# A change to a kernel

A Trainium2 kernel in raw Bass. Each change is traced through the code before it is run; then its result is given, and at the end why.

## The inputs

From the reference program:

~~~python
D_MODEL = 1024
BATCH = 1
SEQ = 512
DEPTH = 1
N_MEM = 256
Q_BLOCK = 128
RMS_EPS = 1e-6
NEG_INF = -1e30
ROPE_THETA = 10000.0
POS_OFFSET_MAX = 1024
DIFF_HEADS = 8
DIFF_HALF_DIM = 32
DIFF_V_DIM = 2 * DIFF_HALF_DIM
DIFF_QK_WIDTH = DIFF_HEADS * 2 * DIFF_HALF_DIM
DIFF_WIDTH = DIFF_HEADS * DIFF_V_DIM
MLA_HEADS = 8
MLA_Q_RANK = 256
MLA_KV_RANK = 128
MLA_NOPE_DIM = 64
MLA_ROPE_DIM = 32
MLA_QK_DIM = MLA_NOPE_DIM + MLA_ROPE_DIM
MLA_V_DIM = 64
MLA_WIDTH = MLA_HEADS * MLA_V_DIM
MIX_WIDTH = DIFF_WIDTH + MLA_WIDTH
IN_SPLITS = (DIFF_QK_WIDTH,
             2 * DIFF_QK_WIDTH,
             2 * DIFF_QK_WIDTH + DIFF_WIDTH,
             2 * DIFF_QK_WIDTH + DIFF_WIDTH + MLA_Q_RANK,
             2 * DIFF_QK_WIDTH + DIFF_WIDTH + MLA_Q_RANK + MLA_KV_RANK)
IN_PROJ_WIDTH = IN_SPLITS[-1] + MLA_ROPE_DIM
MEM_HEADS = 4
MEM_HEAD_DIM = 128
MEM_WIDTH = MEM_HEADS * MEM_HEAD_DIM
N_GROUPS = 4
EXPERTS_PER_GROUP = 8
N_EXPERTS = N_GROUPS * EXPERTS_PER_GROUP
def setup_inputs(seed=0):
    out = dict(first_inputs(seed))
    for name, value in second_inputs(seed + 1).items():
        if name != "x":
            out[name + "_2"] = value
    return out
def setup_inputs(seed=0):
    import zlib
    import numpy as np
    out = dict(_drawn_inputs(seed))
    spreads = {}
    factors = {'diff_lambda_q2': 3.245,
     'diff_lambda_k2': 7.009,
     'norm_cross_g': 8.0,
     'norm_mem_g': 5.101,
     'b_group_router': 5.846,
     'b_expert_router': 3.158,
     'ln_mix_2': 3.029,
     'ln_ffn_2': 2.937,
     'ln_mem_2': 8.0,
     'gdn_norm_2': 5.245,
     'swa_sinks_2': 35.524,
     'ln_kv_2': 8.0}
    for name, (base, spread) in spreads.items():
        noise = np.random.default_rng([zlib.crc32(name.encode()), seed]).standard_normal(out[name].shape)
        drawn = base * np.exp(spread * noise) if base else spread * noise
        out[name] = jnp.asarray(drawn.astype(out[name].dtype))
    for name, factor in factors.items():
        out[name] = (out[name] * factor).astype(out[name].dtype)
    return out
~~~

## The kernel

This version passes the check below. Parts that the changes do not touch are left out, as marked.

~~~python
import math
from collections import defaultdict
from contextlib import ExitStack
import concourse.bass as bass
import numpy as np
from concourse import mybir
F32 = mybir.dt.float32
F32R = mybir.dt.float32r
I32 = mybir.dt.int32
U32 = mybir.dt.uint32
ALU = mybir.AluOpType
ACT = mybir.ActivationFunctionType
AX_X = mybir.AxisListType.X
P = 128
S = 512
D = 1024
KT = D // P
QT = S // P
# ... lines 19 to 25 left out
N_GROUPS, PER_GROUP = 4, 8
N_EXPERTS = N_GROUPS * PER_GROUP
EXPERT_FF = 256
SLOTS = 64
NB_MAX = -(-(2 * S + N_EXPERTS * (SLOTS - 1)) // SLOTS)
SLOT_BITS = SLOTS.bit_length() - 1
N_STATIC = N_EXPERTS - 1
N_MORE = NB_MAX - N_STATIC
RING_X = 16
MEM2_ORDER = (2, 3, 6, 7, 0, 1, 4, 5)
X_AT = 24
ROW_W = D + 4
LAMBDA_INIT = 0.8 - 0.6 * math.exp(0.0)
GDN_HEADS, GDN_D = 6, 128
# ... lines 40 to 42 left out
D_FF = 2816
# ... lines 44 to 49 left out
CONST = {}
_w = 0
for _n, _k in (("ident", P), ("upper", P), ("lower", P), ("incl", P), ("causal", P), ("prev", P),
               ("ones", P), ("perm_mla", P), ("perm_swa", P), ("first_level", P),
               ("levels", 7 * P), ("iota", 56), ("cols", 8), ("band1", 23), ("band2", 14)):
# ... lines 55 to 64 stand in the diff
LISTS_W = _w
VEC = {}
_w = 0
for _n, _k in (("norm_mix", KT), ("norm_cross", KT), ("norm_mem", KT), ("norm_ffn", KT), ("ln_mem", KT),
# ... lines 69 to 82 left out
    for _p, _n in enumerate(FF_PARTS):
# ... lines 84 to 92 left out
class Events:
# ... lines 94 to 100 left out
    def done(self, ins, name, label=None, by=1):
        ins.then_inc(self.sem(name), by)
        self.count[name] = self.count.get(name, 0) + by
        if label is not None:
            self.seen[name, label] = self.count[name]
    def wait(self, eng, name, value):
        if self.waited.get((id(eng), name), 0) < value:
            eng.wait_ge(self.sem(name), value)
            self.waited[id(eng), name] = value
    def need(self, eng, name, label):
        self.wait(eng, name, self.plan[name, label])
    def step(self, eng, ins, name, label=None):
        self.done(ins, name, label)
        self.wait(eng, name, self.count[name])
def program(nc, a, plan):
    with ExitStack() as ctx:
        ev = Events(nc, ctx, plan)
        done, need, step = ev.done, ev.need, ev.step
# ... lines 119 to 125 left out
        X, _ = place("x", [P, KT, S], F32)
        AR, ar_at = place("split_acts", [P, 32, S], F32R)
        AF, _ = place("split_acts_as_f32", [P, 32, S], F32, ar_at)
        WRAW, w_at = place("w_raw", [P, RING, 1024], F32)
        WH, _ = place("w_high", [P, SPLIT, 1024], F32R)
        WL, _ = place("w_low", [P, SPLIT, 1024], F32R)
        W_PLACES, _ = place("w_places", [P, RING + 2 * SPLIT, 1024], F32, w_at)
        H, h_at = place("h", [P, 8, S], F32)
        HR, _ = place("h_as_split", [P, 8, S], F32R, h_at)
        R_TILE = H[:, 7, :]
        SC, sc_at = place("scratch", [P, 2, S], F32)
        SCI, _ = place("scratch_as_int", [P, 2, S], I32, sc_at)
        G, g_at = place("g", [P, 24, S], F32)
        GR, _ = place("g_as_split", [P, 24, S], F32R, g_at)
        GI, _ = place("g_as_int", [P, 24, S], I32, g_at)
        CB, _ = place("consts", [P, CONST_W], F32)
        VB, _ = place("vectors", [P, VEC_W], F32)
        ROOTS, _ = place("roots", [P, 64], F32)
        LB, _ = place("lists", [P, LISTS_W], F32)
        COL, col_at = place("columns", [P, 96], F32)
        COLI, _ = place("columns_as_int", [P, 96], I32, col_at)
        COLU, _ = place("columns_as_uint", [P, 96], U32, col_at)
        pairs = [ctx.enter_context(nc.psum_tensor(f"ps_pair{i}", [P, 2, 512], F32)) for i in range(2)]
        ps_t = [ctx.enter_context(nc.psum_tensor(f"ps_turn{i}", [P, 512], F32)) for i in range(2)]
        ps_o, ps_m = (ctx.enter_context(nc.psum_tensor(n, [P, 512], F32)) for n in ("ps_out", "ps_shared"))
        ps_lin, ps_s = ([q[:, i, :] for i in range(2)] for q in pairs)
        def const(name, rows=P):
            o, w = CONST[name]
            return CB[0:rows, o:o + w]
        def col(i, rows=slice(0, P)):
            o = CONST["cols"][0] + i
            return CB[rows, o:o + 1]
        def vec(name, i=0, n=1, rows=slice(0, P)):
            o = VEC[name][0] + i
# ... lines 160 to 166 stand in the diff
        evacuated = [ctx.enter_context(nc.semaphore(f"evacuated{i}")) for i in range(BANKS)]
        def wait_evac(eng, t):
            eng.wait_ge(evacuated[t % BANKS], t // BANKS + 1)
# ... lines 170 to 299 left out
        class Norm:
            def __init__(self, name, kt, width, src, gain, dst, high, low, wait_src, wait_dst=None, scale=1.0 / D,
# ... lines 302 to 341 left out
            def scalar_squares(self, act):
                w = self.width
                ev.wait(act, "ld_const", 16)
# ... lines 345 to 531 left out
        def scaled(dest, by=None, waits=None):
# ... lines 533 to 549 left out
        class Transposes:
# ... lines 551 to 554 left out
            def tensor(self, pe):
                if self.wait_first:
                    self.wait_first(pe)
                for g, (blocks, _, waits) in enumerate(self.groups):
# ... lines 559 to 564 left out
                    for b, (src, at_) in enumerate(blocks):
                        rows = src.shape[0]
# ... lines 567 to 579 left out
        class Attention:
# ... lines 581 to 692 left out
            def pe_scores(self, pe, n):
# ... lines 694 to 696 left out
                for j, (h, i, r) in enumerate(members):
# ... lines 698 to 700 left out
                    done(pe.matmul(self.member(self.bank(m), j, w), lhs, rhs, start=True, stop=True,
                                   skip_group_check=True), "att_pe", ("scores", m, j))
# ... lines 703 to 945 left out
        class Angles:
            def __init__(self, name, pos, inv, sign, cos, sin, wait, scratch):
                self.name, self.pos, self.inv, self.sign, self.scratch = name, pos, inv, sign, scratch
                self.cos, self.sin, self.wait = cos, sin, wait
# ... lines 950 to 964 left out
            def angles(self, dve):
                st = lambda ins, label=None: step(dve, ins, "angle_dve", label)
                self.wait(dve)
# ... lines 968 to 1001 left out
        class Rope:
            def __init__(self, name, tiles, rows, perm, cos, sin, waits):
# ... lines 1004 to 1018 left out
            def vector(self, dve):
                r = slice(0, self.rows)
                need(dve, "angle_act", (self.angles, True))
                for k, x in enumerate(self.tiles):
# ... lines 1023 to 1031 left out
                    ev.wait(dve, "rope_dve", here)
# ... lines 1033 to 1081 left out
        def in_waits(dve, j):
            n = IN_ORDER[j]
            if 10 <= n < 12:
                dve.wait_ge(ev.sem("turn_pe"), plan["turn_pe", diff_v[n - 10].t0])
# ... lines 1086 to 1098 left out
        def causal_pv(v, heads_per_tile=2):
            def pv(h):
                rows = slice(64 * (h % 2), 64 * (h % 2) + 64)
# ... lines 1102 to 1223 left out
        class DiffNorm:
# ... lines 1225 to 1242 left out
            def totals(self, dve):
                dve.wait_ge(ev.sem("att_act"), plan["att_act", ("out", diff.o0 + 3)])
# ... lines 1245 to 1314 left out
        n_mem.sq = n_mem.total = H[:, 0:4, :].rearrange("p k s -> p (k s)")
# ... lines 1316 to 1346 left out
        n_mem2.sq = n_mem2.total = H[:, 0:4, :].rearrange("p k s -> p (k s)")
# ... lines 1348 to 1351 left out
        wide_gi = GI[:, :, :].rearrange("p k s -> p (k s)")
        GU32, _ = place("g_as_uint", [P, 24, S], U32, g_at)
        wide_gu = GU32[:, :, :].rearrange("p k s -> p (k s)")
        ROWS = wide_g[:, 4 * S:4 * S + QT * ROW_W].rearrange("p (i w) -> p i w", w=ROW_W)
        XB_AT = 4 * S + QT * ROW_W
        XB = wide_g[:, XB_AT:XB_AT + 2 * ROW_W].rearrange("p (q w) -> p q w", w=ROW_W)
# ... lines 1358 to 1367 stand in the diff
        SEL2 = G[:, 1, 192:224].rearrange("p (t c) -> p t c", c=8)
        EXPS = G[:, 1, 224:244].rearrange("p (t c) -> p t c", c=5)
        G1 = G[:, 1, 256:272].rearrange("p (t c) -> p t c", c=4)
        PICK = [G[:, 1, 288 + 32 * q:320 + 32 * q].rearrange("p (t c) -> p t c", c=8) for q in range(2)]
        few = lambda i: G[:, 1, 352 + 4 * i:356 + 4 * i].unsqueeze(2)
# ... lines 1373 to 1378 left out
        DEST, FBLK, FROW = (G[:, 3, 256 + 8 * k:264 + 8 * k] for k in range(3))
        DESTI, DBLK, DROW = (GI[:, 3, 280 + 8 * k:288 + 8 * k] for k in range(3))
        OF_ROW = AF[:, 28, :].rearrange("p (c r) -> p c r", r=SLOTS)
        OF_BLK = AF[:, 29, 0:8 * NB_MAX].rearrange("p (c b) -> p c b", b=NB_MAX)
# ... lines 1383 to 1385 left out
        RSTD = ROWS[:, :, D:D + 1]
        turn_banks = (ps_t[0], ps_t[1], ps_s[0], ps_s[1])
        ps_logits, ps_ranks = ps_o, ps_m
        def listed(name):
            o, w = LISTS[name]
            return LB[:, o:o + w]
# ... lines 1392 to 1401 stand in the diff
                    (listed("extra_slot"), N_EXPERTS, -float(SLOTS), float(SLOTS * (N_EXPERTS - 1)))):
                done(dve.tensor_scalar(out, const("iota")[:, 0:n], times, plus, ALU.mult, ALU.add), "route_dve", "lists")
            need(dve, "route_dve", "lists")
        def router_gain(dve):
            load_waits(dve, "router", "vec")
            step(dve, dve.tensor_tensor(RW, RW, vec("norm_ffn", 0, KT).unsqueeze(2).to_broadcast([P, KT, 36]),
# ... lines 1408 to 1445 left out
        def ranks_tensor(pe):
# ... lines 1447 to 1450 left out
            for j in range(1, QT):
                pe.matmul(rank(32 * j, 128), const("ones"), BOTH[:, 0:128 - 32 * j], start=False, stop=(j == QT - 1),
                          skip_group_check=True)
            for j in range(QT):
                last = pe.matmul(rank(128, 160), const("ones"), BOTH[:, 32 * j:32 * j + 32], start=(j == 0),
                                 stop=(j == QT - 1), skip_group_check=True)
            done(last, "route_pe", "ranks")
# ... lines 1458 to 1467 stand in the diff
            done(act.activation(EXPS, EXPS, ACT.Exp), "route_act", "exp")
            act.activation(ROOTS[:, 63:64], col(C_EPS), ACT.Silu)
        def router_vector(dve):
            st = lambda ins, label=None: step(dve, ins, "route_dve", label)
            ts, tt = dve.tensor_scalar, dve.tensor_tensor
            wide = lambda f, n: f.to_broadcast([P, QT, n])
# ... lines 1474 to 1519 left out
            st(dve.tensor_reduce(DEST, HOT.rearrange("p t k e -> p (t k) e"), AX_X, ALU.add))
            st(dve.tensor_copy(DESTI, DEST))
            st(ts(DROW, DESTI, SLOTS - 1, None, ALU.bitwise_and))
            st(ts(DBLK, DESTI, SLOT_BITS, None, ALU.arith_shift_right))
            st(dve.tensor_copy(FROW, DROW))
            st(dve.tensor_copy(FBLK, DBLK))
# ... lines 1526 to 1538 stand in the diff
            st(ts(BLK_E, G[0:1, 3, 384:384 + N_MORE], float(N_EXPERTS - 1), None, ALU.min))
# ... lines 1540 to 1546 stand in the diff
                                        op1=ALU.mult))
            st(dve.reciprocal(WTS[:, :, 0:1], few(1)))
            st(tt(WTS[:, :, 1:2], WTS[:, :, 0:1], EXPS[:, :, 4:5], ALU.mult), "weights")
        memo_beside = defaultdict(list)
        for at_, stage in zip((0, 2, 4), n_mem2.steps()):
            memo_beside[at_].append(stage)
# ... lines 1553 to 1559 left out
        msem = lambda n: ctx.enter_context(nc.semaphore(n))
        x_load = [msem(f"x_load{s}") for s in range(RING_X)]
        extra_load = [msem(f"extra_load{p}") for p in range(3)]
        mem2_done, mem2_taken = msem("mem2_done"), msem("mem2_taken")
        piece_done, extra_free = msem("piece_done"), msem("extra_free")
        x_rows = [msem(f"x_rows{q}") for q in range(2)]
        x_scaled, x_turned, x_ready = (msem(n) for n in ("x_scaled", "x_turned", "x_ready"))
        m_silu, m_hidden, h_turned, h_taken, y_taken = (msem(n) for n in ("m_silu", "m_hidden", "h_turned", "h_taken",
                                                                          "y_taken"))
        pe_go, x_go = msem("pe_go"), msem("x_go")
# ... lines 1570 to 1577 stand in the diff
              for q in range(2)]
        SG = [G[high_rows, 2 + q, 0:256] for q in range(2)]
        HID = [G[high_rows, 2 + q, 256:512] for q in range(2)]
        YB = SC
# ... lines 1582 to 1591 left out
        macros = []
# ... lines 1593 to 1604 left out
        for kind, b in macros:
# ... lines 1606 to 1617 left out
        def wait_place(sp, r, extras=None):
# ... lines 1619 to 1627 left out
            elif queue[r - RING_X][0] is None:
                sp.wait_ge(extra_free, 3 * extras + queue[r - RING_X][1] + 1)
            else:
                sp.wait_ge(piece_done, served[queue[r - RING_X]])
        def load_piece(sp, r, extras=None):
            b, p = queue[r]
            wait_place(sp, r, extras)
# ... lines 1635 to 1640 left out
        def load_extra(sp, r0):
# ... lines 1642 to 1644 left out
            with sp.Fori(0, cnt) as j:
                e = sp.value_load(BLK_E[:, bass.ds(j, 1)], min_val=0, max_val=N_EXPERTS - 1)
                for p in range(3):
                    sp.wait_ge(extra_free, 3 * j + p + 1)
                    sp.dma_start(halves_of((r0 + p) % RING_X),
# ... lines 1650 to 1660 stand in the diff
                if r == place_of[None, 0]:
# ... lines 1662 to 1667 stand in the diff
                sp.wait_ge(piece_done, place_free(FIRST_RAW + t % RING // 2))
                load_tile(sp, t)
        def splits_free(act):
            for s in range(FIRST_SPLIT, FIRST_SPLIT + SPLIT):
                act.wait_ge(piece_done, place_free(s))
        def gate_up(pe, x, half, out, piece):
            for k in range(KT):
                w = piece(k // 4)
                xs = x[:, k, half * SLOTS:(half + 1) * SLOTS]
                at_ = 512 * (k % 4)
                pe.matmul(out[rows, 0:256], xs, w[:, at_:at_ + 256], start=(k == 0), stop=(k == KT - 1),
                          skip_group_check=True)
# ... lines 1680 to 1683 left out
        def down(pe, h, out, piece):
            w = piece(2)
            for k in range(2):
                for n in range(2):
                    last = pe.matmul(out[n * SLOTS:(n + 1) * SLOTS, :], h[:, k * SLOTS:(k + 1) * SLOTS],
                                     w[:, k * 1024 + n * 512:k * 1024 + n * 512 + 512], start=(k == 0), stop=(k == 1),
                                     skip_group_check=True)
# ... lines 1691 to 1694 left out
        def mem2_product(pe, i, k0, k1):
# ... lines 1696 to 1700 left out
            for k in range(k0, k1):
                if i == 0:
                    need(pe, "norm_dve", ("mem2", "h", k))
                at_ = 1024 * (i % 2) + k * P
# ... lines 1705 to 1716 left out
        def mem2_turn(pe, l):
# ... lines 1718 to 1722 left out
            for t in range(2):
                for c in range(2):
                    at_ = (2 * t + c) * P
# ... lines 1726 to 1753 left out
        def turn_x(pe, q):
# ... lines 1755 to 1758 left out
            for k in range(KT):
                at_ = (k % 4) * P
                last = pe.transpose(ps_t[k // 4][:, at_ + n.start:at_ + n.stop], XB[n, q % 2, k * P:(k + 1) * P],
                                    ident[n, n])
            last.then_inc(x_turned, 1)
        XTE, X_PAIRS = XT[(X_AT // 2 + 1) % 2], -(-N_STATIC // 2)
# ... lines 1765 to 1776 left out
        def moe_tensor(pe):
# ... lines 1778 to 1781 left out
            pe.sem_inc(extra_free, 3)
            turn_x(pe, 0)
            for kind, b in macros:
# ... lines 1785 to 1797 left out
                elif kind == "down":
                    pe.wait_ge(h_taken, b + 1)
                    if b >= 2:
                        pe.wait_ge(y_taken, b - 1)
                    if b == X_AT:
                        pe.wait_ge(e_taken, extras + 1)
# ... lines 1804 to 1810 left out
                else:
                    extras = n_extra(pe)
                    pe.wait_ge(x_ready, X_AT // 2 + 1)
                    pe.wait_ge(y_taken, X_AT - 1)
                    with pe.Fori(0, extras) as j:
                        pe.wait_ge(e_scaled, j + 1)
                        pe.sem_inc(pe_go, 1)
# ... lines 1818 to 1826 left out
                        pe.wait_ge(e_hidden, j + 1)
                        pe.sem_inc(pe_go, 1)
                        turn_hidden(pe, HID[0], ps_gu[0]).then_inc(e_h_turned, 1)
                        pe.wait_ge(e_h_taken, j + 1)
                        pe.wait_ge(e_taken, j + 1)
                        pe.wait_ge(extra_load[2], 16 * j + 16)
                        for p, last in down(pe, HT[:, 0, :], ps_y[0], lambda p: piece_at(None, p)):
# ... lines 1834 to 1840 stand in the diff
                    act.activation(SG[b % 2], ps_gu[b % 2][rows, 0:256], ACT.Silu).then_inc(m_silu, 1)
                elif kind == "turn":
                    act.wait_ge(h_turned, b + 1)
                    act.copy(HT[:, b % 2, :], ps_gu[b % 2][:, 256:384]).then_inc(h_taken, 1)
# ... lines 1845 to 1875 stand in the diff
        def x_pair_scale(dve, q):
            dve.wait_ge(x_rows[q % 2], 16 * (q // 2 + 1))
            scale_rows(dve, XB[0:min(P, (N_STATIC - 2 * q) * SLOTS), q % 2, :]).then_inc(x_scaled, 1)
        def x_pair_take(dve, q):
            dve.wait_ge(x_turned, q + 1)
            n = min(P, (N_STATIC - 2 * q) * SLOTS)
# ... lines 1882 to 1886 left out
        def moe_vector(dve):
            x_pair_scale(dve, 0)
            x_pair_take(dve, 0)
            for kind, b in macros:
# ... lines 1891 to 1899 left out
                elif kind == "extra":
                    extras = n_extra(dve)
                    with dve.Fori(0, extras) as j:
                        dve.wait_ge(e_rows, 16 * j + 16)
                        scale_rows(dve, XE).then_inc(e_scaled, 1)
                        dve.wait_ge(e_turned, j + 1)
                        dve.tensor_tensor(XTE[:, :, 0:SLOTS], ps_t[0][:, :].rearrange("p (k t) -> p k t", t=SLOTS),
                                          gain_of(0, KT, SLOTS), ALU.mult).then_inc(e_ready, 1)
                        dve.wait_ge(e_silu, j + 1)
# ... lines 1909 to 1944 stand in the diff
                done(pool.tensor_tensor(YG(i, 0), ROWS[:, i, 0:D], FINAL_ROW, ALU.mult), "comb_pool", ("gained", i))
            need(pool, "roots_act", "final1")
            for k in range(KT):
                need(pool, *n_mix0.ready(k))
                pool.wait_ge(ba_done, QT)
                step(pool, pool.tensor_tensor(X[:, k, :], X[:, k, :], R_FINAL1, ALU.mult), "final1_pool")
# ... lines 1951 to 1956 stand in the diff
        fl.append(On(tensor=moe_tensor, scalar=moe_scalar, vector=moe_vector, gpsimd=moe_gpsimd))
        fl += [On(scalar=splits_free), Prime(MEMO_END), Prime(MEMO_END + 1)]
        banks_of = lambda i: ps_t if i % 2 else ps_s
        ba_done = msem("ba_done")
# ... lines 1961 to 1979 left out
        def combine_tensor(pe):
            need(pe, "row_act", 1)
            pe.wait_ge(h_taken, N_STATIC)
            pe.wait_ge(y_taken, N_STATIC)
# ... lines 1984 to 2019 left out
        def combine_vector(dve):
            st = lambda ins, label=None: step(dve, ins, "comb_dve", label)
            st(dve.tensor_tensor(GAIN_MIX0, vec("norm_final", 0, KT), vec("ln_mix0", 0, KT), ALU.mult), "gain")
            ev.wait(dve, "ld_ba", 32)
            for t in range(2):
                st(dve.tensor_tensor(WBA[:, t], WBA[:, t], GAIN_MIX0.unsqueeze(2).to_broadcast([P, KT, GDN_HEADS]),
# ... lines 2026 to 2032 stand in the diff
            n_mix0.vector(dve)
            r1, r12, ss2 = ROOTS[:, 0:4], ROOTS[:, 4:8], ROOTS[:, 36:40]
            need(dve, "comb_act", "std1")
# ... lines 2036 to 2072 left out
        wide = lambda c_, n=GDN_HEADS: c_.unsqueeze(1).to_broadcast([P, n, P])
# ... lines 2074 to 2106 left out
        def gates_vector(dve):
            st = lambda ins, label=None: step(dve, ins, "gate_dve", label)
            ts, tt = dve.tensor_scalar, dve.tensor_tensor
# ... lines 2110 to 2175 left out
        tokens = lambda c: slice(c * P, (c + 1) * P)
# ... lines 2177 to 2216 left out
        turned_sem = {"k": msem("keys_turned"), "q": msem("queries_turned")}
        diagonal_added = msem("diagonal_added")
# ... lines 2219 to 2254 left out
        def products(c, free):
# ... lines 2256 to 2283 left out
            def gpsimd(pool):
                need(pool, "c_dve", ("R", c, 0, 0))
                masked(pool, c, 1)
                pool.tensor_tensor(INT[c], INT[c], wide(ident), ALU.add).then_inc(diagonal_added, 1)
# ... lines 2288 to 2509 left out
        def out0_feed(k0, k1, cs, src, waits, label):
            at_ = lambda f, k: f[:, k0 + k:k1 + k, cs]
# ... lines 2512 to 2634 left out
        def swiglu(l, n, following, hidden_hi, hidden_lo, beside=None):
            for p, width in enumerate(FF_PARTS):
                name = f"gu{l}{p}"
                def take_act(act, j, t, out, name=name, width=width, p=p):
# ... lines 2639 to 2642 left out
                    else:
                        if i == 0 and p:
                            wait_products(act, f"down{l}{p - 1}")
# ... lines 2646 to 2679 left out
        angles_s = Angles("swa", GI[:, 16, :], col(C_INV_SWA), col(C_SIGN_SWA), cos_s, sin_s,
                          lambda e: load_waits(e, "pos2"), (g(18), g(19), GI[:, 19, :]))
        swa_angles = {0: [On(vector=angles_s.angles)], 6: [On(vector=angles_s.signed)]}
        for n, at_ in ((0, 1), (1, 7)):
# ... lines 2684 to 2690 left out
        raw_copied, raw_swapped, swap_signed, rope_joined = (msem(n) for n in ("raw_copied", "raw_swapped",
                                                                               "swap_signed", "rope_joined"))
        tables_made = msem("tables_made")
# ... lines 2694 to 2733 left out
        def window_mask(dve):
            need(dve, "norm_pe", ("kv", "sum"))
            dve.tensor_scalar(MINUS_SINKS, vec("sinks", 0, SWA_HEADS), -1.0, None, ALU.mult).then_inc(tables_made, 1)
            dve.tensor_copy(SINK_PAIRS.rearrange("p (h a) -> p h a", a=2),
                            vec("sinks", 0, SWA_HEADS).unsqueeze(2).to_broadcast([P, SWA_HEADS, 2])).then_inc(tables_made, 1)
# ... lines 2739 to 2752 left out
        pair_scored, pair_exped, pair_turned, pair_copied, pair_summed, pair_high, pair_low = (
            msem(n) for n in ("pair_scored", "pair_exped", "pair_turned", "pair_copied", "pair_summed", "pair_high",
                              "pair_low"))
        pair_columns, pair_top, pair_probs = (msem(n) for n in ("pair_columns", "pair_top", "pair_probs"))
# ... lines 2757 to 2759 left out
        columns_at, _n = {}, 0
# ... lines 2761 to 2770 left out
        class HeadPairs:
            def group(self, n):
                return (*HEAD_PAIRS[n // 2], n % 2)
            def rows(self, r):
# ... lines 2775 to 2781 left out
            def cols(self, n, at_, r=None, a_=None):
# ... lines 2783 to 2808 left out
            def pe_scores(self, pe, n):
                kind, c, half = self.group(n)
# ... lines 2811 to 2814 left out
                for a_ in range(2):
                    i = 2 * half + a_
                    for r in range(2):
# ... lines 2818 to 2822 left out
                        pe.matmul(self.score(r, a_), q, keys, start=True, stop=True,
                                  skip_group_check=True).then_inc(pair_scored, 1)
            def dve_max(self, dve, n):
                kind, c, half = self.group(n)
# ... lines 2827 to 2834 left out
                for r in range(2):
                    dve.wait_ge(pair_scored, 4 * n + 3 + r)
                    for a_ in range(2):
                        part, h = self.score(r, a_), 2 * c + r
                        dve.tensor_tensor_reduce(out=part, in0=WINDOW[:, 2 * half + a_, :], in1=part,
                                                 scale=-(SWA_DH ** -0.5), scalar=MINUS_SINKS[:, h:h + 1], op0=ALU.add,
                                                 op1=ALU.min, accum_out=self.cols(n, 0, r, a_)).then_inc(pair_columns, 1)
                dve.wait_ge(pair_columns, columns_at["least", n])
                dve.tensor_tensor(self.cols(n, 24), top, SINK_PAIRS[:, 4 * c:4 * c + 4], ALU.add).then_inc(pair_top, 1)
            def act_exp(self, act, n):
# ... lines 2845 to 2850 left out
                for r in range(2):
                    for a_ in range(2):
                        act.activation(self.prob(n, r, a_), self.score(r, a_), ACT.Exp, bias=self.cols(n, 0, r, a_),
                                       scale=-1.0 if kind == "window" else MEM_DH2 ** -0.5,
                                       accum_out=self.cols(n, 8, r, a_)).then_inc(pair_exped, 1)
            def dve_probs(self, dve, n):
                total, inverse = self.cols(n, 8), self.cols(n, 16)
                dve.wait_ge(pair_exped, 4 * n + 4)
                if self.group(n)[0] == "window":
                    dve.tensor_tensor(total, total, self.cols(n, 24), ALU.add).then_inc(pair_columns, 1)
# ... lines 2861 to 2869 left out
            def pe_turn(self, pe, n):
                for r in range(2):
# ... lines 2872 to 2876 left out
                    for a_ in range(2):
                        for b in range(2):
                            at_ = P * self.slot(n, a_, b)
# ... lines 2880 to 2887 left out
            def pe_values(self, pe, n):
                kind, c, half = self.group(n)
# ... lines 2890 to 2898 left out
                for block, a_, width, slot, first, last_ in parts:
                    for r in range(2):
# ... lines 2901 to 2903 left out
                        last = pe.matmul(ps_o[self.rows(r), q0:q0 + width * P], v,
                                         self.turned(n, r)[:, slot * P:(slot + width) * P], start=first, stop=last_,
                                         skip_group_check=True)
# ... lines 2907 to 2956 left out
        def _(sp):
# ... lines 2958 to 2971 left out
            need(sp, "route_dve", "rstd")
            for i in range(QT):
                need(sp, "rows_act", ("copy", 1, i))
                done(sp.dma_start(rows_h[i * P:(i + 1) * P, :], ROWS[:, i, :]), "st_rows", by=16)
            for t in range(2):
# ... lines 2977 to 2984 stand in the diff
                need(sp, "norm_dve", ("final", "h", k))
                done(sp.dma_start(a["out"][:, k, :], X[:, k, :]), "st_out", by=16)
            ev.wait(sp, "st_out", 16 * KT)
        @block.gpsimd
        def _(pool):
            done(pool.dma_start(GI[:, 16, :], a["pos"].partition_broadcast(P)), "ld_pos", by=16)
            done(pool.dma_start(COLI[:, 40:44], a["pos_col"]), "ld_posc", by=16)
# ... lines 2992 to 2999 stand in the diff
            done(pool.dma_start(raw1, a["mem2_t"]), "ld_mem2", by=16)
            moe_gpsimd(pool)
            for stage in chunk_steps:
                stage.gpsimd(pool)
            need(pool, "c_act", ("square", QT - 1, 1))
            done(pool.dma_start(GI[:, 16, :], a["pos2"].partition_broadcast(P)), "ld_pos2", by=16)
# ... lines 3006 to 3026 left out
def _constants():
# ... lines 3028 to 3040 left out
    cols = np.zeros((P, 8), np.float64)
    r = (q - 64) % 32
    cols[:, C_INV_MLA] = np.where((q >= 64) & (q < 96), 10000.0 ** (-(2.0 * (r % 16)) / 32), 0)
    cols[:, C_SIGN_MLA] = np.where(r < 16, -1, 1)
    e = q % 64
    cols[:, C_INV_SWA] = np.where(e < 16, 500000.0 ** (-(2.0 * (e % 8)) / 16), 0)
# ... lines 3047 to 3052 stand in the diff
    return np.ascontiguousarray(np.concatenate([np.asarray(c[n], np.float32) for n in CONST], axis=1))
def _vectors(i):
    col = lambda v: v.reshape(-1, P).T
    row = lambda v: np.broadcast_to(v.reshape(1, -1), (P, v.size))
    few = lambda v: np.concatenate([v.reshape(-1, 1), np.zeros((P - v.size, 1), v.dtype)])
    v = {"norm_mix": col(i["norm_mix_g"]), "norm_cross": col(i["norm_cross_g"]), "norm_mem": col(i["norm_mem_g"]),
# ... lines 3059 to 3070 left out
def _arrays(i):
# ... lines 3072 to 3099 left out
    for l in range(2):
        a[f"w_out{l}"] = _tiles(i["w_out_2"][l], _blocks(KT))
        at = 0
        for p, n in enumerate(FF_PARTS):
            gate, up = _blocks(n, P, at * P), _blocks(n, P, D_FF + at * P)
# ... lines 3105 to 3125 left out
~~~

## The check

Each version is built for the chip and then run in the instruction-level simulator with its race detector on. The run must end, and the outputs must be finite and agree with the reference within bounds. A version can fail by a data race, a semaphore race, a deadlock, NaN or inf, wrong values, a read of memory that it has not written, or a refusal by the build. The simulator fills memory that was never written with NaN and refuses most reads of bytes that still belong to an earlier tile.

## Change 1, to the kernel above

~~~diff
--- before.py
+++ after.py
@@ -55,10 +55,10 @@
     CONST[_n] = (_w, _k)
     _w += _k
 CONST_W = _w
-C_INV_MLA, C_SIGN_MLA, C_INV_SWA, C_SIGN_SWA, C_TOKEN, C_EPS = range(6)
+C_INV_MLA, C_SIGN_MLA, C_INV_SWA, C_SIGN_SWA, C_TOKEN, C_EPS, C_FIRST, C_SECOND = range(8)
 LISTS = {}
 _w = 0
-for _n, _k in (("rows", SLOTS), ("blocks", NB_MAX), ("tokens", QT), ("down4", N_GROUPS), ("down8", PER_GROUP),
+for _n, _k in (("rows", SLOTS), ("blocks", NB_MAX), ("tokens", 2 * QT), ("down4", N_GROUPS), ("down8", PER_GROUP),
                ("first_slot", N_EXPERTS), ("extra_slot", N_EXPERTS)):
     LISTS[_n] = (_w, _k)
     _w += _k
@@ -160,7 +160,7 @@
             return VB[rows, o:o + n]
         ident = const("ident")
         rows_h = nc.dram_tensor("rows_h", [S, ROW_W], F32).ap()
-        rows_y = nc.dram_tensor("rows_y", [NB_MAX * SLOTS, D], F32).ap()
+        rows_y = nc.dram_tensor("rows_y", [2 * S, D], F32).ap()
         w_loaded = [ctx.enter_context(nc.semaphore(f"w_loaded{i}")) for i in range(RING)]
         high_ready, low_ready, tile_done = (ctx.enter_context(nc.semaphore(n))
                                             for n in ("high_ready", "low_ready", "tile_done"))
@@ -1358,10 +1358,12 @@
         KEEP = XB_AT + 2 * ROW_W
         HT = wide_g[:, KEEP:KEEP + 2 * P].rearrange("p (q c) -> p q c", c=P)
         KEEP += 2 * P
-        IDS, YIDX, ID_X = wide_gi[:, KEEP:KEEP + 33], wide_gu[:, KEEP + 33:KEEP + 41], wide_gi[0:SLOTS, KEEP + 41:KEEP + 42]
+        IDS, ID_X, ID_Y = wide_gi[:, KEEP:KEEP + 33], wide_gi[0:SLOTS, KEEP + 41:KEEP + 42], wide_gu[:, KEEP + 42:KEEP + 43]
         BLK_E, N_BLK = wide_gi[0:1, KEEP + 48:KEEP + 48 + N_MORE], wide_gi[0:1, KEEP + 66:KEEP + 67]
         WTS = wide_g[:, KEEP + 72:KEEP + 80].rearrange("p (t k) -> p t k", k=2)
         XE = wide_g[0:SLOTS, KEEP + 80:KEEP + 80 + ROW_W]
+        HALF_ROWS = wide_gu[:, KEEP + 80 + ROW_W:KEEP + 80 + ROW_W + NB_MAX]
+        OF_SLOT = GI[:, 3, 304:304 + NB_MAX]
         RW = G[:, 0, 0:KT * 36].rearrange("p (k c) -> p k c", c=36)
         LG = G[:, 1, 0:QT * 36].rearrange("p (t c) -> p t c", c=36)
         SEL = G[:, 1, 160:192].rearrange("p (t c) -> p t c", c=8)
@@ -1392,10 +1394,12 @@
         def make_lists(dve):
             even, odd = -(-N_STATIC // 2), N_STATIC // 2
             blocks = listed("blocks")
+            by_choice = listed("tokens").rearrange("p (t k) -> p t k", k=2)
             for out, n, times, plus in (
                     (listed("rows")[:, 0:56], 56, 1.0, 0.0), (listed("rows")[:, 56:SLOTS], SLOTS - 56, 1.0, 56.0),
                     (blocks[:, 0:even], even, 2.0, 0.0), (blocks[:, even:NB_MAX - odd], N_MORE, 1.0, float(N_STATIC)),
-                    (blocks[:, NB_MAX - odd:], odd, 2.0, 1.0), (listed("tokens"), QT, float(P), col(C_TOKEN)),
+                    (blocks[:, NB_MAX - odd:], odd, 2.0, 1.0),
+                    (by_choice[:, :, 0], QT, 2.0 * P, col(C_FIRST)), (by_choice[:, :, 1], QT, 2.0 * P, col(C_SECOND)),
                     (listed("down4"), N_GROUPS, -1.0, float(N_GROUPS)),
                     (listed("down8"), PER_GROUP, -1.0, float(PER_GROUP)),
                     (listed("first_slot"), N_EXPERTS, float(SLOTS), 0.0),
@@ -1458,10 +1462,9 @@
         def ids_tensor(pe):
             need(pe, "route_dve", "places")
             for c in range(2 * QT):
-                pe.matmul(ps_ranks[0:SLOTS, 256:289], OF_ROW[:, c, :], OF_BLK[:, c, 0:33], start=(c == 0),
-                          stop=(c == 2 * QT - 1), skip_group_check=True)
-                last = pe.matmul(ps_ranks[SLOTS:P, 256:271], OF_ROW[:, c, :], OF_BLK[:, c, 33:48], start=(c == 0),
-                                 stop=(c == 2 * QT - 1), skip_group_check=True)
+                for half in (slice(0, SLOTS), slice(SLOTS, P)):
+                    last = pe.matmul(ps_ranks[half, 256:256 + NB_MAX], OF_ROW[:, c, :], OF_BLK[:, c, :], start=(c == 0),
+                                     stop=(c == 2 * QT - 1), skip_group_check=True)
             done(last, "route_pe", "ids")
         def router_scalar(act):
             need(act, "route_dve", "args")
@@ -1526,13 +1529,15 @@
             places = lambda name, n: listed(name).unsqueeze(1).to_broadcast([P, 2 * QT, n])
             st(tt(OF_BLK, places("blocks", NB_MAX), FBLK.unsqueeze(2).to_broadcast([P, 2 * QT, NB_MAX]),
                   ALU.is_equal))
-            by_tile = OF_BLK.rearrange("p (t k) b -> p t (k b)", k=2)
-            st(tt(by_tile, by_tile, wide(listed("tokens").unsqueeze(2), 2 * NB_MAX), ALU.mult))
+            st(tt(OF_BLK, OF_BLK, listed("tokens").unsqueeze(2).to_broadcast([P, 2 * QT, NB_MAX]), ALU.mult))
             st(tt(OF_ROW, places("rows", SLOTS), FROW.unsqueeze(2).to_broadcast([P, 2 * QT, SLOTS]), ALU.is_equal),
                "places")
             need(dve, "route_pe", "ids")
-            st(dve.tensor_copy(IDS[:, 0:15], ps_ranks[:, 256:271]), "ids")
-            st(dve.tensor_copy(IDS[0:SLOTS, 15:33], ps_ranks[0:SLOTS, 271:289]), "more ids")
+            st(ts(OF_SLOT, ps_ranks[:, 256:256 + NB_MAX], 2.0 * S, None, ALU.add), "more ids")
+            st(ts(IDS[SLOTS:P, 0:15], OF_SLOT[SLOTS:P, 33:48], 1, None, ALU.arith_shift_right))
+            st(ts(IDS[0:SLOTS, :], OF_SLOT[0:SLOTS, 0:33], 1, None, ALU.arith_shift_right), "ids")
+            in_half = CONST["band2"][0] + 7
+            st(ts(HALF_ROWS, OF_SLOT, 2.0, CB[:, in_half:in_half + 1], ALU.mult, ALU.add), "slots")
             st(tt(TABLE, END[0:1, :].unsqueeze(1).to_broadcast([1, N_MORE, 32]),
                   const("iota", 1)[:, 0:N_MORE].unsqueeze(2).to_broadcast([1, N_MORE, 32]), ALU.is_lt))
             st(dve.tensor_reduce(G[0:1, 3, 384:384 + N_MORE], TABLE, AX_X, ALU.add))
@@ -1540,7 +1545,6 @@
             st(dve.memset(G[0:1, 3, 384:385], float(N_EXPERTS - 1)))
             st(dve.tensor_copy(BLK_E[:, 0:1], G[0:1, 3, 384:385]))
             st(ts(N_BLK, END[0:1, 31:32], 1.0, None, ALU.add), "plan")
-            st(dve.tensor_copy(YIDX, DEST))
             need(dve, "route_act", "exp")
             st(dve.tensor_reduce(few(0), EXPS[:, :, 0:4], AX_X, ALU.add))
             st(dve.scalar_tensor_tensor(out=few(1), in0=EXPS[:, :, 4:5], scalar=1.0, in1=few(0), op0=ALU.add,
@@ -1570,8 +1574,8 @@
         y_stored = [msem(f"y_stored{q}") for q in range(2)]
         e_ids, e_rows, e_scaled, e_turned, e_ready = (msem(n) for n in ("e_ids", "e_rows", "e_scaled", "e_turned",
                                                                         "e_ready"))
-        e_silu, e_hidden, e_h_turned, e_h_taken, e_taken, e_stored = (
-            msem(n) for n in ("e_silu", "e_hidden", "e_h_turned", "e_h_taken", "e_taken", "e_stored"))
+        e_silu, e_hidden, e_h_turned, e_h_taken, e_taken, e_stored, e_free = (
+            msem(n) for n in ("e_silu", "e_hidden", "e_h_turned", "e_h_taken", "e_taken", "e_stored", "e_free"))
         rows = slice(0, SLOTS)
         high_rows = slice(SLOTS, P)
         XT = [AF[:, 28 + 2 * q:30 + 2 * q, :].rearrange("p k s -> p (k s)").rearrange("p (k t) -> p k t", t=P)
@@ -1650,11 +1654,14 @@
                                  a["w_experts"][bass.ds(e, 1), 2 * p:2 * p + 2, :, :].rearrange(
                                      "a c p n -> (a p) c n")).then_inc(extra_load[p], 16)
             return cnt
-        def store_y(act, b):
-            act.wait_ge(y_taken, b + 1)
-            for n in range(2):
-                act.dma_start(rows_y[b * SLOTS:(b + 1) * SLOTS, n * 512:(n + 1) * 512],
-                             YB[n * SLOTS:(n + 1) * SLOTS, b % 2, :]).then_inc(y_stored[b % 2], 16)
+        def scatter(pool, y, slots):
+            return pool.indirect_dma_start(out=rows_y.rearrange("r (n d) -> (r n) d", n=2),
+                                           out_offset=bass.IndirectOffsetOnAxis(ap=slots, axis=0), in_=y,
+                                           in_offset=None, bounds_check=4 * S - 1, oob_is_err=False)
+        def scatter_y(pool, b):
+            at_ = b // 2 if b % 2 == 0 else 33 + b // 2
+            pool.wait_ge(y_taken, b + 1)
+            scatter(pool, YB[:, b % 2, :], HALF_ROWS[:, at_:at_ + 1]).then_inc(y_stored[b % 2], 16)
         def moe_sync(sp):
             extras = None
             for r in range(RING_X, len(queue)):
@@ -1662,6 +1669,14 @@
                     extras = load_extra(sp, r)
                 elif queue[r][0] is not None:
                     load_piece(sp, r, extras)
+            return extras
+        def load_y(sp, extras):
+            for q in range(2):
+                sp.wait_ge(y_stored[q], 16 * ((N_STATIC + 1 - q) // 2))
+            sp.wait_ge(e_stored, 16 * extras)
+            for i in range(QT):
+                done(sp.dma_start(YGS(i), rows_y[2 * i * P:2 * (i + 1) * P, :].rearrange("(p k) d -> p (k d)", k=2)),
+                     f"ld_y{i}", by=16)
         place_free = lambda s: max(served[queue[r]] for r in range(s, len(queue), RING_X) if queue[r][0] is not None)
         def first_tiles(sp):
             for t in range(MEMO_END, MEMO_END + RING):
@@ -1834,7 +1849,7 @@
                             last.then_inc(extra_free, 1)
         def moe_scalar(act):
             act.sem_inc(e_taken, 1)
-            act.sem_inc(e_stored, 32)
+            act.sem_inc(e_free, 1)
             for kind, b in macros:
                 if kind == "gate":
                     act.wait_ge(piece_done, served[b, 1])
@@ -1845,31 +1860,25 @@
                 elif kind == "down":
                     act.wait_ge(piece_done, served[b, 2])
                     if b >= 2:
-                        act.wait_ge(y_stored[b % 2], 32 * (b // 2))
+                        act.wait_ge(y_stored[b % 2], 16 * (b // 2))
                     if b == X_AT:
-                        act.wait_ge(e_stored, 32 * extras + 32)
+                        act.wait_ge(e_free, extras + 1)
                     act.copy(YB[:, b % 2, :], ps_y[b % 2][:, :]).then_inc(y_taken, 1)
-                    store_y(act, b)
                     if b == 12:
                         final_row_scalar(act)
                 elif kind == "memory":
                     mem2_take(act, b)
                 else:
                     extras = n_extra(act)
-                    act.wait_ge(y_stored[0], 32 * (X_AT // 2))
-                    ev.wait(act, "st_fill", 16)
+                    act.wait_ge(y_stored[0], 16 * (X_AT // 2))
                     with act.Fori(0, extras) as j:
                         act.wait_ge(extra_free, 3 * j + 5)
                         act.activation(SG[0], ps_gu[0][rows, 0:256], ACT.Silu).then_inc(e_silu, 1)
                         act.wait_ge(e_h_turned, j + 1)
                         act.copy(HT[:, 0, :], ps_gu[0][:, 256:384]).then_inc(e_h_taken, 1)
                         act.wait_ge(extra_free, 3 * j + 6)
-                        act.wait_ge(e_stored, 32 * j + 32)
+                        act.wait_ge(e_free, j + 1)
                         act.copy(YB[:, 0, :], ps_y[0][:, :]).then_inc(e_taken, 1)
-                        act.wait_ge(e_taken, j + 2)
-                        for n in range(2):
-                            act.dma_start(rows_y[bass.ds((j + N_STATIC) * SLOTS, SLOTS), n * 512:(n + 1) * 512],
-                                          YB[n * SLOTS:(n + 1) * SLOTS, 0, :]).then_inc(e_stored, 16)
         def scale_rows(dve, x):
             return dve.tensor_scalar(x[:, 0:D], x[:, 0:D], x[:, D:D + 1], None, ALU.mult)
         gain_of = lambda k0, n, t: vec("norm_ffn", k0, n).unsqueeze(2).to_broadcast([P, n, t])
@@ -1909,36 +1918,41 @@
                         dve.tensor_tensor(HID[0], SG[0], ps_gu[0][high_rows, 0:256], ALU.mult).then_inc(e_hidden, 1)
         def gather(pool, out, ids):
             return pool.indirect_dma_start(out=out, out_offset=None, in_=rows_h,
-                                           in_offset=bass.IndirectOffsetOnAxis(ap=ids, axis=0))
+                                           in_offset=bass.IndirectOffsetOnAxis(ap=ids, axis=0), bounds_check=S - 1,
+                                           oob_is_err=False)
+        def gather_pair(pool, q):
+            if q >= 2:
+                pool.wait_ge(x_turned, q - 1)
+            n = slice(0, min(P, (N_STATIC - 2 * q) * SLOTS))
+            gather(pool, XB[n, q % 2, :], IDS[n, q:q + 1]).then_inc(x_rows[q % 2], 16)
         def moe_gpsimd(pool):
             need(pool, "route_dve", "ids")
             ev.wait(pool, "st_rows", 16 * QT)
-            for q in range(X_PAIRS):
-                if q >= 2:
-                    pool.wait_ge(x_turned, q - 1)
-                n = slice(0, min(P, (N_STATIC - 2 * q) * SLOTS))
-                gather(pool, XB[n, q % 2, :], IDS[n, q:q + 1]).then_inc(x_rows[q % 2], 16)
-                if q == X_AT // 2 + 1:
+            for q in range(3):
+                gather_pair(pool, q)
+            need(pool, "route_dve", "slots")
+            for kind, b in macros:
+                if kind == "gate":
+                    if b % 2 == 0 and b // 2 + 3 < X_PAIRS:
+                        gather_pair(pool, b // 2 + 3)
+                elif kind == "down" and b == X_AT - 1:
                     extras = n_extra(pool)
                     with pool.Fori(0, extras) as j:
                         pool.tensor_copy(ID_X, IDS[0:SLOTS, bass.ds(j + 16, 1)]).then_inc(e_ids, 1)
-                        pool.wait_ge(e_ids, j + 1)
+                        pool.wait_ge(e_ids, 2 * j + 1)
                         pool.sem_inc(x_go, 1)
                         gather(pool, XE, ID_X).then_inc(e_rows, 16)
+                        pool.tensor_copy(ID_Y, HALF_ROWS[:, bass.ds(j + 16, 1)]).then_inc(e_ids, 1)
+                        pool.wait_ge(e_ids, 2 * j + 2)
                         pool.wait_ge(e_turned, j + 1)
+                        pool.wait_ge(e_taken, j + 2)
                         pool.sem_inc(x_go, 1)
-            need(pool, "route_dve", "weights")
-            ev.wait(pool, "st_fill", 16)
-            for q in range(2):
-                pool.wait_ge(y_stored[q], 32 * ((N_STATIC + 1 - q) // 2))
-            pool.wait_ge(e_stored, 32 * extras + 32)
-            pool.sem_inc(x_go, 1)
-            for i in range(QT):
-                for q in range(2):
-                    done(pool.indirect_dma_start(
-                        out=YG(i, q), out_offset=None, in_=rows_y, in_offset=bass.IndirectOffsetOnAxis(
-                            ap=YIDX[:, 2 * i + q:2 * i + q + 1], axis=0), bounds_check=NB_MAX * SLOTS - 1),
-                        f"ld_y{i}{q}", by=16)
+                        scatter(pool, YB[:, 0, :], ID_Y).then_inc(e_stored, 16)
+                        pool.wait_ge(e_stored, 16 * j + 16)
+                        pool.sem_inc(e_free, 1)
+                    scatter_y(pool, b)
+                elif kind == "down":
+                    scatter_y(pool, b)
             need(pool, "row_act", 1)
             for i in range(QT):
                 need(pool, "comb_dve", ("sum", i))
@@ -1951,6 +1965,7 @@
                 done(pool.tensor_scalar(X[:, k, :], X[:, k, :], vec("norm_final", k), None, ALU.mult),
                      "final1_pool", k)
         YG = lambda i, q: AF[:, 16 + 4 * i + 2 * q:18 + 4 * i + 2 * q, :].rearrange("p k s -> p (k s)")
+        YGS = lambda i: AF[:, 16 + 4 * i:20 + 4 * i, :].rearrange("p k s -> p (k s)")
         FINAL_ROW = H[:, 0:2, :].rearrange("p k s -> p (k s)")
         R_FINAL1, R_MIX0 = H[:, 6, :], H[:, 7, :]
         GAIN_MIX0 = ROOTS[:, 48:56]
@@ -2026,7 +2041,7 @@
                                      ALU.mult), "wba")
             for i in range(QT):
                 for q in range(2):
-                    ev.wait(dve, f"ld_y{i}{q}", 16)
+                    ev.wait(dve, f"ld_y{i}", 16)
                     st(dve.scalar_tensor_tensor(out=ROWS[:, i, 0:D], in0=YG(i, q), scalar=WTS[:, i, q:q + 1],
                                                 in1=ROWS[:, i, 0:D], op0=ALU.mult, op1=ALU.add),
                        ("sum", i) if q else None)
@@ -2977,8 +2992,9 @@
                 done(sp.dma_start(WBA[:, t].rearrange("p k c -> p (k c)"), a["w_ba"][t]), "ld_ba", by=16)
             for r in range(FIRST_SPLIT, RING_X):
                 load_piece(sp, r)
-            moe_sync(sp)
+            extras = moe_sync(sp)
             first_tiles(sp)
+            load_y(sp, extras)
             for t in range(MEMO_END + RING, N_TILES):
                 load_tile(sp, t)
             for k in range(KT):
@@ -2992,8 +3008,6 @@
             need(pool, "rope_dve", ("mla_q", MLA_HEADS))
             wait_products(pool, "ukv")
             done(pool.dma_start(raw1, a["mem_t"]), "ld_mem", by=16)
-            done(pool.dma_start(rows_y[N_EXPERTS * SLOTS:, :].rearrange("(n p) d -> p n d", p=SLOTS),
-                                CB[rows, 0:D].unsqueeze(1).to_broadcast([SLOTS, N_MORE - 1, D])), "st_fill", by=16)
             need(pool, *mla.last)
             done(pool.dma_start(RW, a["router_w"]), "ld_router", by=16)
             need(pool, *n_mem.ready(KT - 1))
@@ -3047,6 +3061,7 @@
     cols[:, C_SIGN_SWA] = np.where(e < 8, -1, 1)
     cols[:, C_TOKEN] = q
     cols[:, C_EPS] = EPS
+    cols[:, C_FIRST], cols[:, C_SECOND] = 2 * q - 2 * S, 2 * q + 1 - 2 * S
     c["cols"] = cols
     c["band1"] = np.broadcast_to(np.arange(23) == 11, (P, 23))
     c["band2"] = np.arange(14)[None, :] == 6 + p // 64
~~~

### Trace

1. The hunks in diff order.
 - Constants: columns 6 and 7 of `cols` become `C_FIRST`, `C_SECOND`. `tokens` grows from 4 to 8 columns.
 - `rows_y` shrinks to [1024, 1024].
 - `YIDX` goes; `ID_Y`, `HALF_ROWS` (48 columns) and `OF_SLOT` (GI tile 3, 304:352) come.
 - `make_lists` fills tokens per choice. `ids_tensor` writes 48 columns on both partition halves of `ps_ranks`. `router_vector` derives IDS and `HALF_ROWS`.
 - Semaphore `e_free` is added. `store_y` on ScalarE becomes `scatter_y` on GpSimd, and `y_stored` counts 16 per block instead of 32.
 - `load_y` on sync replaces eight indirect loads; `YGS` is its view.
 - Gathers get bounds; the pool program follows `macros`; the `st_fill` store goes.

2. Do the new list values encode slots correctly? `cols` has width 8, so indices 6 and 7 fit. Token values are 256t + 2q + k − 1024, that is 2·token + k − 1024, from −1024 to −1. An occupied slot can never hold 0, so 0 means empty. `ts(OF_SLOT, ps_ranks[:, 256:256 + NB_MAX], 2.0 * S, None, ALU.add)` gives 2·token + k, or 1024 when empty. `IDS` is that shifted right by one: the token, or 512. All are small integers, exact in fp32.

3. Does the column order match the users? NB_MAX is ceil((1024 + 32·63)/64) = 48, N_MORE = 17. Block columns are 0..15 for blocks 0,2,..,30, then 16..32 for 31..47, then 33..47 for 1,3,..,29. `at_ = b // 2 if b % 2 == 0 else 33 + b // 2` gives b=0→0, b=1→33, b=29→47, b=30→15. The extras use j + 16. IDS rows 64:128 take columns 33:48 for pairs 0..14; pair 15 uses only 64 rows. The mapping agrees.

4. PSUM: does interleaving two halves break accumulation? The halves are partitions 0:64 and 64:128, different quadrants. The Trainium skill's PSUM page says the zero region is bank by written quadrant, so each half's `start=(c == 0)` leaves the other alone. Columns 256:304 fit in 512. `"more ids"` now marks the only PSUM read and comes before `"ids"`; no pool read uses IDS before `"ids"`.

5. `HALF_ROWS` is 2·OF_SLOT plus column 7 of `band2`, which is `7 == 6 + p // 64`: 0 below partition 64, 1 above. `down` places column half n at partitions 64n, so partition p of YB is half p // 64 of slot p % 64. The view `"r (n d) -> (r n) d"` has 2048 rows. An empty slot yields 2048 or 2049, above `4 * S - 1` = 2047, and is dropped under `oob_is_err=False`. Every (token, choice) lands once, so all 1024 rows are written and the fill is not needed.

6. What do empty slots now read? Index 512 exceeds `S - 1`, so a row of XB or XE keeps old bytes. XB spans G elements 6160..8216 and XE 8552..9580. G is the large work area of earlier stages, and tile 16 holds positions from `ld_pos`; the remaining writers are in omitted lines. Later pairs keep rows scaled a few times over. Each token is its own stationary column in `gate_up` and `down`, and its result row is dropped. Nothing printed shows a NaN reaching the output; full prior coverage cannot be confirmed.

7. Semaphores of the static blocks. ScalarE copies block b after `y_stored[b % 2]` ≥ 16·(b // 2): b=2 needs 16, b=23 needs 176 (blocks 1..21, eleven), b=30 needs 240. Scatter b waits `y_taken` b + 1. Two scatters of one parity cannot be in flight together, so each threshold belongs to definite DMAs.

8. Extras. `e_free` starts at 1; ScalarE waits j + 1, copies, and `e_taken` becomes j + 2. Pool waits for that, scatters, waits 16j + 16, then increments. `e_ids` goes up by two per trip, matching 2j + 1 and 2j + 2. ID_X is reused after `e_turned`, ID_Y after `e_stored`. Block 24 waits extras + 1.

9. Can pool block ahead of the extras? Gate 20 issues pair 13 and gate 22 pair 14. Gate 24 issues pair 15 and waits `x_turned` ≥ 14, which means pair 13 has been turned. The extras write `XTE` = XT[1], so pair 13 is turned after them. If `macros` had gate 24 ahead of down 23, pool would stop there while TensorE waited in the extras. The order of `macros` is in omitted lines. An extra stage placed after turn 23 or down 23 fits every printed wait, so the question stays open, as a risk.

10. `load_y`. It waits 16·16 and 16·15 for 16 even and 15 odd blocks, then 16·extras. `YGS(3)` covers AF 28..31, the XT buffers; completed scatters imply that all gates were consumed. Row 2(128i + p) + k lands in partition p, half k, matching `YG(i, q)`. `first_tiles` before it waits on pieces that TensorE serves. VectorE waits `ld_y{i}` at 16. The removed `"weights"` wait covered `YIDX`, which goes together with the indirect loads that read it.

11. DRAM writes. Scatters b and b + 1 use different `y_stored` semaphores and may overlap in time. The DMA page of the Trainium skill requires unique destination indices within one DMA; here the indices within `bounds_check` are unique across all of them, so no bytes coincide. Only a checker that takes an indirect destination as the whole tensor could object.

12. Legality: `HALF_ROWS` at 9580..9628 begins where XE ends, and OF_SLOT begins at 304 where DROW ends. The shift acts on int32, as `DBLK` does, and pool touches only SBUF.

13. Weighing: indices, counts and layouts close. The open risks are pool's position relative to the extras, stale rows, and treatment of overlapping scatters. None is shown to fail. The riskiest new access is the `rows_y` scatter followed by the direct load, closed by `sp.wait_ge(y_stored[q], 16 * ((N_STATIC + 1 - q) // 2))`. The forecast is a pass.

Verdict before the run: it passes the check (chance of passing: 66 in 100).

### Result

The version produced NaN or inf.

~~~text
NonfiniteError: ps_pair1 has 10 nonfinite elements, 0.06103515625%
~~~

## Trying a fix

The message counts 10 nonfinite elements in `ps_pair1`; 10 is 0.06103515625% of 16384, which is the 64 by 256 output of one `gate_up` matmul, so `ps_gu` likely lies in that pair. An empty slot gives OF_SLOT 1024 and, after `ts(IDS[0:SLOTS, :], OF_SLOT[0:SLOTS, 0:33], 1, None, ALU.arith_shift_right)`, id 512. With `bounds_check=S - 1` the gather skips it. The row keeps old G bytes, `scale_rows` multiplies them by an equally old column D, and products likely overflow. The old kernel gathered token 0 there. A repair must give every `XB` and `XE` row finite data. Masking the id serves static pairs and extras at once; clearing the buffers would still rescale kept rows pair after pair. `HALF_ROWS` must keep 1024, so it is computed first.

~~~diff
--- before.py
+++ after.py
@@ -1535,8 +1535,9 @@
             need(dve, "route_pe", "ids")
             st(ts(OF_SLOT, ps_ranks[:, 256:256 + NB_MAX], 2.0 * S, None, ALU.add), "more ids")
+            in_half = CONST["band2"][0] + 7
+            st(ts(HALF_ROWS, OF_SLOT, 2.0, CB[:, in_half:in_half + 1], ALU.mult, ALU.add), "slots")
+            st(ts(OF_SLOT, OF_SLOT, 2 * S - 1, None, ALU.bitwise_and))
             st(ts(IDS[SLOTS:P, 0:15], OF_SLOT[SLOTS:P, 33:48], 1, None, ALU.arith_shift_right))
             st(ts(IDS[0:SLOTS, :], OF_SLOT[0:SLOTS, 0:33], 1, None, ALU.arith_shift_right), "ids")
-            in_half = CONST["band2"][0] + 7
-            st(ts(HALF_ROWS, OF_SLOT, 2.0, CB[:, in_half:in_half + 1], ALU.mult, ALU.add), "slots")
             st(tt(TABLE, END[0:1, :].unsqueeze(1).to_broadcast([1, N_MORE, 32]),
                   const("iota", 1)[:, 0:N_MORE].unsqueeze(2).to_broadcast([1, N_MORE, 32]), ALU.is_lt))
~~~

The mask 1023 turns 1024 into 0 and leaves 0 to 1023 alone, so every gathered row is a written row of `rows_h`, as before the change. `HALF_ROWS` still sends empty slots to 2048 or 2049, which the scatter drops. The in-place step is ordered by `st`, and "slots" now precedes "ids", which pool's waits allow. What remains is a second fault that the early stop hid: pool's place among `macros`, or the checker's view of overlapping scatters. Chance of passing: 77 in 100.

The patched version passed the check.

The run confirms that in-bounds ids end the nonfinite values, though not which write left them, and the patched version was not run on a chip. "which is the 64 by 256 output" is not settled: the 128 by 128 hidden turn has 16384 elements too. That `ps_gu` lies there and that products overflow are guesses at left-out lines. The patch cures the fault but gives up the skipped gathers; clearing `XB` and `XE` in `moe_gpsimd` before the first gather could keep them, but a token's row kept from an earlier pair would still be scaled again each time.

## Why change 1 failed

The deciding rule is in the code: under `oob_is_err=False` an index above `bounds_check` is dropped, and its destination row keeps its old bytes. Before the change the id matmul left 0 for an empty slot, so a finite row of `rows_h` overwrote it. Harm to a chip is unclear: empty slots' results are dropped by the scatter bounds, but nothing printed settles whether a nonfinite row spoils its neighbours in `pe.transpose`.

The trace in hindsight. Step 6 went wrong. It found that "a row of XB or XE keeps old bytes", then closed with "Nothing printed shows a NaN reaching the output". That assumed harmless leftovers, and that only the output matters, although the result counts nonfinite values on the way.

It named rows scaled "a few times over", but the first trip through each buffer has no earlier token. `x[:, D:D+1]` of a never-gathered row is whatever `G` held: the second buffer of `XB` (`q` = 1) puts that column at element 8212, in tile 16, where positions were once loaded. Following `scale_rows` there would have shown old bits multiplied by old bits, of a size that nothing printed bounds.

Step 13 listed stale rows as a risk, yet ranked it unproven. The risks of steps 9 and 11, pool order and overlapping scatters, stand in the patched version too, and its simulator run met no fault there.

To carry over. When a gather is changed so that empty slots go out of bounds and are dropped, find who writes the skipped destination rows first, and carry their old bytes, scale columns included, through every later operation.
